# Stick-breaking attention: sums of the later key blocks built once on GpSimd, replacing the per-block ones matmuls in the remainder accumulation

A Trainium2 kernel in raw Bass, reviewed for correctness before it was run.

## The reference

~~~python
import jax, jax.numpy as jnp
from jax import lax
import numpy as np
D_MODEL = 1024
BATCH = 1
SEQ = 512
DEPTH = 2
ATT_HEAD_DIM = 64
ATT_DIM = D_MODEL // 2
ATT_HEADS = ATT_DIM // ATT_HEAD_DIM
Q_BLOCK = 128
CONV_DIM = D_MODEL // 2
CONV_WIDTH = 3
POOL_WINDOWS = (2, 4, 8, 16)
N_POOL_GROUPS = len(POOL_WINDOWS)
POOL_DIM = D_MODEL // 2
POOL_GROUP_DIM = POOL_DIM // N_POOL_GROUPS
N_BRANCHES = 3
BRANCH_DIM = D_MODEL // 2
IN_COLS = 3 * ATT_DIM + 3 * CONV_DIM + POOL_DIM + N_BRANCHES * D_MODEL
PEER_HEADS = 8
N_KEYS = 128
N_EXPERTS = N_KEYS * N_KEYS
PEER_QUERY_DIM = 256
PEER_HALF_DIM = PEER_QUERY_DIM // 2
PEER_TOPK = 16
PEER_TOKEN_CHUNK = 128
PLE_DIM = 256
RMS_EPS = 1e-6
kernel_name = "hybrid_stickbreak_conv_pool_peer"
def rmsnorm(x, g):
    xf = x.astype(jnp.float32)
    y = xf * lax.rsqrt(jnp.mean(xf * xf, axis=-1, keepdims=True) + RMS_EPS)
    return (y * g.astype(jnp.float32)).astype(x.dtype)
def stick_breaking_attention(q, k, v):
    b, h, s, dh = q.shape
    nb = s // Q_BLOCK
    scale = dh ** -0.5
    q_blocks = q.reshape(b, h, nb, Q_BLOCK, dh).transpose(2, 0, 1, 3, 4)
    k_pos = jnp.arange(s)
    def block(args):
        blk, q_blk = args
        q_pos = blk * Q_BLOCK + jnp.arange(Q_BLOCK)
        mask = k_pos[None, :] < q_pos[:, None]
        z = jnp.einsum('bhqd,bhkd->bhqk', q_blk, k).astype(jnp.float32) * scale
        log_beta = jax.nn.log_sigmoid(z)
        log_stay = jnp.where(mask, jax.nn.log_sigmoid(-z), 0.0)
        log_remain = lax.cumsum(log_stay, axis=3, reverse=True) - log_stay
        w = jnp.where(mask, jnp.exp(log_beta + log_remain), 0.0)
        return jnp.einsum('bhqk,bhkd->bhqd', w.astype(v.dtype), v)
    out = lax.map(block, (jnp.arange(nb), q_blocks))
    return out.transpose(1, 2, 0, 3, 4).reshape(b, h, s, dh)
def causal_short_conv(u, w):
    s = u.shape[1]
    up = jnp.pad(u, ((0, 0), (CONV_WIDTH - 1, 0), (0, 0)))
    return sum(w[j] * up[:, j:j + s] for j in range(CONV_WIDTH))
def causal_pool_mixer(u, pool_w):
    s = u.shape[1]
    pos = jnp.arange(s)
    outs = []
    for gi, win in enumerate(POOL_WINDOWS):
        ug = u[..., gi * POOL_GROUP_DIM:(gi + 1) * POOL_GROUP_DIM].astype(jnp.float32)
        cs = jnp.cumsum(ug, axis=1)
        shifted = jnp.pad(cs, ((0, 0), (win, 0), (0, 0)))[:, :s]
        count = jnp.minimum(pos + 1, win).astype(jnp.float32)
        pooled = (cs - shifted) / count[None, :, None] - ug
        outs.append(jnp.einsum('bsc,cd->bsd', pooled.astype(u.dtype), pool_w[gi]))
    return jnp.concatenate(outs, axis=-1)
def peer_ffn(xn, w_query, sub_keys, expert_u, expert_v):
    b, s, d = xn.shape
    q = jnp.einsum('bsd,dn->bsn', xn, w_query).reshape(b, s, PEER_HEADS, 2, PEER_HALF_DIM)
    scores = jnp.einsum('bshpc,hpkc->bshpk', q, sub_keys).astype(jnp.float32)
    half_vals, half_idx = lax.top_k(scores, PEER_TOPK)
    cand_vals = (half_vals[..., 0, :, None] + half_vals[..., 1, None, :]).reshape(
        b, s, PEER_HEADS, PEER_TOPK * PEER_TOPK)
    cand_idx = (half_idx[..., 0, :, None] * N_KEYS + half_idx[..., 1, None, :]).reshape(
        b, s, PEER_HEADS, PEER_TOPK * PEER_TOPK)
    top_vals, top_pos = lax.top_k(cand_vals, PEER_TOPK)
    expert_idx = jnp.take_along_axis(cand_idx, top_pos, axis=-1)
    gates = jax.nn.softmax(top_vals, axis=-1)
    n_chunks = (b * s) // PEER_TOKEN_CHUNK
    n_sel = PEER_HEADS * PEER_TOPK
    xc = xn.reshape(n_chunks, PEER_TOKEN_CHUNK, d)
    ic = expert_idx.reshape(n_chunks, PEER_TOKEN_CHUNK, n_sel)
    gc = gates.reshape(n_chunks, PEER_TOKEN_CHUNK, n_sel).astype(xn.dtype)
    def chunk(args):
        x_t, i_t, g_t = args
        u = jnp.take(expert_u, i_t, axis=0)
        act = jax.nn.gelu(jnp.einsum('ted,td->te', u, x_t)) * g_t
        return jnp.einsum('te,ted->td', act, jnp.take(expert_v, i_t, axis=0))
    return lax.map(chunk, (xc, ic, gc)).reshape(b, s, d)
def setup_inputs(seed: int = 0) -> dict:
    key = jax.random.key(seed)
    ks = jax.random.split(key, 20)
    def nrm(k, shape, scale):
        return jax.random.normal(k, shape, jnp.float32) * scale
    return {
        "x": nrm(ks[0], (BATCH, SEQ, D_MODEL), 1.0),
        "p": nrm(ks[1], (DEPTH, BATCH, SEQ, PLE_DIM), 1.0),
        "norm_mix": 1.0 + nrm(ks[2], (DEPTH, D_MODEL), 0.02),
        "w_in": nrm(ks[3], (DEPTH, D_MODEL, IN_COLS), D_MODEL ** -0.5),
        "q_norm": 1.0 + nrm(ks[4], (DEPTH, ATT_HEAD_DIM), 0.02),
        "k_norm": 1.0 + nrm(ks[5], (DEPTH, ATT_HEAD_DIM), 0.02),
        "conv_w": nrm(ks[6], (DEPTH, CONV_WIDTH, CONV_DIM), CONV_WIDTH ** -0.5),
        "pool_w": nrm(ks[7], (DEPTH, N_POOL_GROUPS, POOL_GROUP_DIM, POOL_GROUP_DIM), POOL_GROUP_DIM ** -0.5),
        "pool_scale": 1.0 + nrm(ks[8], (DEPTH, POOL_DIM), 0.02),
        "w_branch": nrm(ks[9], (DEPTH, N_BRANCHES, BRANCH_DIM, D_MODEL), BRANCH_DIM ** -0.5),
        "w_out": nrm(ks[10], (DEPTH, D_MODEL, D_MODEL), D_MODEL ** -0.5),
        "norm_ffn": 1.0 + nrm(ks[11], (DEPTH, D_MODEL), 0.02),
        "w_query": nrm(ks[12], (DEPTH, D_MODEL, PEER_HEADS * PEER_QUERY_DIM), D_MODEL ** -0.5),
        "sub_keys": nrm(ks[13], (DEPTH, PEER_HEADS, 2, N_KEYS, PEER_HALF_DIM), PEER_HALF_DIM ** -0.5),
        "expert_u": nrm(ks[14], (DEPTH, N_EXPERTS, D_MODEL), D_MODEL ** -0.5),
        "expert_v": nrm(ks[15], (DEPTH, N_EXPERTS, D_MODEL), PEER_HEADS ** -0.5),
        "norm_ple": 1.0 + nrm(ks[16], (DEPTH, D_MODEL), 0.02),
        "w_ple_gate": nrm(ks[17], (DEPTH, D_MODEL, D_MODEL), D_MODEL ** -0.5),
        "w_ple_proj": nrm(ks[18], (DEPTH, PLE_DIM, D_MODEL), PLE_DIM ** -0.5),
    }
def reference(x, p, norm_mix, w_in, q_norm, k_norm, conv_w, pool_w, pool_scale, w_branch,
              w_out, norm_ffn, w_query, sub_keys, expert_u, expert_v, norm_ple,
              w_ple_gate, w_ple_proj):
    b, s, _ = x.shape
    splits = np.cumsum([ATT_DIM, ATT_DIM, ATT_DIM, CONV_DIM, CONV_DIM, CONV_DIM, POOL_DIM])
    h = x
    for i in range(DEPTH):
        xn = rmsnorm(h, norm_mix[i])
        proj = jnp.einsum('bsd,dn->bsn', xn, w_in[i])
        q, k, v, cb, cc, cu, pu, gate_logits = jnp.split(proj, splits, axis=-1)
        def heads(t):
            return t.reshape(b, s, ATT_HEADS, ATT_HEAD_DIM).transpose(0, 2, 1, 3)
        qh = rmsnorm(heads(q), q_norm[i])
        kh = rmsnorm(heads(k), k_norm[i])
        att = stick_breaking_attention(qh, kh, heads(v))
        att = att.transpose(0, 2, 1, 3).reshape(b, s, ATT_DIM)
        conv = cb * causal_short_conv(cc * cu, conv_w[i])
        pool = causal_pool_mixer(pu, pool_w[i]) * pool_scale[i]
        branches = jnp.stack([att, conv, pool], axis=2)
        branch_d = jnp.einsum('bsjc,jcd->bsjd', branches, w_branch[i])
        gates = jax.nn.sigmoid(gate_logits.reshape(b, s, N_BRANCHES, D_MODEL))
        mixed = jnp.sum(gates * branch_d, axis=2)
        h = h + jnp.einsum('bsd,de->bse', mixed, w_out[i])
        h = h + peer_ffn(rmsnorm(h, norm_ffn[i]), w_query[i], sub_keys[i], expert_u[i], expert_v[i])
        ple_gate = jax.nn.sigmoid(jnp.einsum('bsd,de->bse', rmsnorm(h, norm_ple[i]), w_ple_gate[i]))
        h = h + ple_gate * jnp.einsum('bsr,rd->bsd', p[i], w_ple_proj[i])
    return h
_drawn_inputs = setup_inputs
def setup_inputs(seed=0):
    import zlib
    import numpy as np
    out = dict(_drawn_inputs(seed))
    spreads = {}
    factors = {'q_norm': 4.365, 'k_norm': 4.07, 'pool_scale': 2.696, 'norm_ple': 32.829}
    for name, (base, spread) in spreads.items():
        noise = np.random.default_rng([zlib.crc32(name.encode()), seed]).standard_normal(out[name].shape)
        drawn = base * np.exp(spread * noise) if base else spread * noise
        out[name] = __import__('jax').numpy.asarray(drawn.astype(out[name].dtype))
    for name, factor in factors.items():
        out[name] = (out[name] * factor).astype(out[name].dtype)
    return out
~~~

## The kernel before

This version passed the check below.

Parts that the change does not touch are left out, as marked.

~~~python
import concourse.bass as bass
from concourse import mybir
from contextlib import ExitStack, contextmanager
P = 128
D, SEQ, DEPTH = 1024, 512, 2
DC = D // P
DH, SCALE_ROOT = 64, 8.0
NBLK = SEQ // P
PAIRS = 4
GROUPS = 4
NB = 3
HP, NK, TOPK = 16, 128, 16
PH = HP // 2
SLOTS = PH * TOPK
EPS = 1e-6
RING, RAW, AHEAD = 8, 4, 4
EG = 4
NG = NK // EG
MT = 3
M = MT * P
N_MIX = 0
N_GATE = N_MIX + 8 * PAIRS
N_BR = N_GATE + NB * DC
N_OUT = N_BR + NB * DC // 2
N_QRY = N_OUT + DC
N_U = N_QRY + HP
N_V = N_U + NK
N_PT = N_V + NK
N_PLE = N_PT + 4
T = N_PLE + DC
assert T % RING == 0 and N_U % RING == 4 and N_V % RING == 4
EARLY = 15
LAST_E = 2 * (EARLY - 1)
X_ODD = N_U + EARLY * EG
X_END = X_ODD + 12 * (EARLY - 1)
assert X_END + 7 * EG == N_PT and NG == 2 * EARLY + 2
TURNS = ((12, 8), (12, 19), (9, 29))
HOT_E, POOL_E, LOOP_E, LAST_T = 36, 100, 100, 116
V_MIX = 0
V_BR = V_MIX + 8 * PAIRS
V_OUT = V_BR + NB * DC
V_QRY = V_OUT + DC
V_PA = V_QRY + HP
V_ADD = V_PA + DC // 2
V_PB = V_ADD + DC
V_ALL = V_PB + DC // 2
A_U = NB * DC
A_PLE = A_U + NK
A_ALL = A_PLE + DC
assert V_ALL % 4 == 0
C_GAIN = 0
C_QG = C_GAIN + DEPTH * 3 * DC
C_KG = C_QG + DEPTH
C_CW = C_KG + DEPTH
C_PS = C_CW + DEPTH * GROUPS * 3
C_WIN = C_PS + DEPTH * GROUPS
C_CNT = C_WIN + GROUPS
C_EPS = C_CNT + GROUPS * 16
C_QEPS = C_EPS + 1
NVEC = C_QEPS + 1
TB = 32
NTB = M // TB
QUADS = M // 4
HOT_END = HOT_E + 4 * NTB
HALF_Q = QUADS // 2
assert TB // 4 == DC and HOT_E + 2 * NTB == EARLY * EG and HOT_END < LOOP_E
DVE_LAYER, DVE_PAIR, DVE_TURN = 197, 11, 2
LOWEST = -3.0e38
class Steps:
    def __init__(self, eng, sem, passed):
        self.eng, self.sem, self.base, self.k, self.passed = eng, sem, 0, 0, passed
    def link(self, ins, apart=False):
        self.k += 1
        ins.then_inc(self.sem, 1)
# ... lines 75 to 85 left out
def trunk_kernel(nc, xT, stream, keys, vec, out):
    f32, f32r, u32 = mybir.dt.float32, mybir.dt.float32r, mybir.dt.uint32
    ALU, ACT, AX = mybir.AluOpType, mybir.ActivationFunctionType, mybir.AxisListType
    gate_table = nc.dram_tensor("gate_table", (NTB, P, NK * TB), f32, kind="Internal").ap()
    early = nc.dram_tensor("early", (P, NK, SEQ), f32, kind="Internal").ap()
# ... lines 91 to 98 left out
    KB = 1024
# ... lines 100 to 107 left out
    negones = sb("negones", o_c + 2048, [P, P])
    tri_r = sb("tri_r", o_c + 1536, [P, P], f32r)
    ones_r = sb("ones_r", o_c + 2048, [P, P], f32r)
    iota = sb("iota", o_c + 2560, [P, NK])
    vt = sb("vt", o_c + 3072, [P, NVEC])
    tailcol = sb("tailcol", o_c + 3712, [P, 1])
    tile0 = sb("tile0", o_c + 3744, [P, 1])
    raw = [sb(f"raw{i}", o_raw + 4 * KB * i, [P, 1024]) for i in range(RAW)]
    hi = [sb(f"hi{i}", o_ring + 8 * KB * i, [P, 1024], f32r) for i in range(RING)]
    lo = [sb(f"lo{i}", o_ring + 8 * KB * i + 4 * KB, [P, 1024], f32r) for i in range(RING)]
    xh = sb("xh", o_x, [P, DC, SEQ], f32r)
    xl = sb("xl", o_x + 16 * KB, [P, DC, SEQ], f32r)
    brh = sb("brh", o_x, [P, 2, GROUPS, SEQ], f32r)
    brl = sb("brl", o_x + 16 * KB, [P, 2, GROUPS, SEQ], f32r)
    sq = sb("sq", o_t + 39 * KB, [P, 2, SEQ])
    sqs = sb("sqs", o_t + 36 * KB, [P, SEQ])
    xt = sb("xt", o_t + 4 * KB, [P, 2, SEQ])
    rs = sb("rs", o_t + 8 * KB, [P, SEQ])
    attE = sb("attE", o_r, [P, NBLK, SEQ])
    attS = sb("attS", o_r + 8 * KB, [P, NBLK, SEQ])
    attW = sb("attW", o_r, [P, NBLK, SEQ])
    attSh = sb("attSh", o_r + 16 * KB, [P, NBLK, SEQ], f32r)
    attSl = sb("attSl", o_r + 8 * KB, [P, NBLK, SEQ], f32r)
    qb = sb("qb", o_r + 24 * KB, [P, SEQ])
    kb = sb("kb", o_r + 26 * KB, [P, SEQ])
    vb = sb("vb", o_r + 28 * KB, [P, NBLK, P])
    vT = sb("vT", o_r + 30 * KB, [P, SEQ])
    qrs = sb("qrs", o_t, [P, SEQ])
    ksq = sb("ksq", o_t + 2 * KB, [P, SEQ])
    ccb = sb("ccb", o_t + 4 * KB, [P, SEQ])
    uc = sb("uc", o_t + 6 * KB, [P, 2 + SEQ])
    pw = sb("pw", o_t + 8256, [P, 5, 16 + SEQ])
    pfirst = sb("pfirst", o_t + 8256 + 10560, [P, 16])
    pv = sb("pv", o_t, [P, SEQ])
    ph = sb("ph", o_r + 30 * KB, [P, SEQ], f32r)
    pl = sb("pl", o_t + 2 * KB, [P, SEQ], f32r)
    BR = sb("BR", o_b, [P, NB, GROUPS, SEQ])
    G3 = sb("G3", o_r, [P, NB, DC, SEQ])
    mh = sb("mh", o_r + 16 * KB, [P, DC, SEQ], f32r)
    ml = sb("ml", o_r + 32 * KB, [P, DC, SEQ], f32r)
    keyh = sb("keyh", o_r, [P, HP, NK], f32r)
# ... lines 149 to 152 left out
    SC = sb("SC", o_t, [P, NBLK, HP, NK])
# ... lines 154 to 170 left out
    LB = sb("LB", o_r + 24 * KB, [P, 2, 4, NK])
    RB = sb("RB", o_r + 28 * KB, [P, 2, 4, NK])
# ... lines 173 to 192 left out
    with ctx:
        bank = [ctx.enter_context(nc.psum_tensor(f"bank{i}", [P, SEQ], f32)) for i in range(8)]
        def sem(name):
            return ctx.enter_context(nc.semaphore(name))
# ... lines 197 to 200 left out
        tile_done = sem("tile_done")
        half_out = sem("half_out")
        vout_ready, turned_back = sem("vout_ready"), sem("turned_back")
        tail_ready, axpy_done = sem("tail_ready"), sem("axpy_done")
        h_in, vrow_in = [sem("h_in0"), sem("h_in1")], [sem(f"vrow_in{i}") for i in range(4)]
        v_out = sem("v_out")
        dve_evac = sem("dve_evac")
        act_evac = sem("act_evac")
        const_ready = sem("const_ready")
        passed = sem("passed")
        sq_ready, sq_used, root_ready = sem("sq_ready"), sem("sq_used"), sem("root_ready")
        xt_ready, xh_ready, xl_ready = sem("xt_ready"), sem("xh_ready"), sem("xl_ready")
        ple_added = sem("ple_added")
        qk_sq, qk_ssq, qk_root = sem("qk_sq"), sem("qk_ssq"), sem("qk_root")
        v_turned, v_ready = sem("v_turned"), sem("v_ready")
        z_ready, abs_ready, ln_ready, sp_ready = sem("z_ready"), sem("abs_ready"), sem("ln_ready"), sem("sp_ready")
        sp_masked, arg_ready, w_ready, w_masked = sem("sp_masked"), sem("arg_ready"), sem("w_ready"), sem("w_masked")
        sp_hi, sp_lo, signs_ready = sem("sp_hi"), sem("sp_lo"), sem("signs_ready")
        pv_ready, pv_taken = sem("pv_ready"), sem("pv_taken")
        pooled, pooled_hi, pooled_lo = sem("pooled"), sem("pooled_hi"), sem("pooled_lo")
        br_hi, br_lo, mix_ready, mix_hi, mix_lo = sem("br_hi"), sem("br_lo"), sem("mix_ready"), sem("mix_hi"), sem("mix_lo")
        keys_hi, keys_lo, qh_ready, scores_out, sc_ready = sem("keys_hi"), sem("keys_lo"), sem("qh_ready"), sem("scores_out"), sem("sc_ready")
        top_ready, ex_ready, slots_ready, turned, tabs_ready = sem("top_ready"), sem("ex_ready"), sem("slots_ready"), sem("turned"), sem("tabs_ready")
        hot_ready = sem("hot_ready")
        hot_used = sem("hot_used")
        staged = sem("staged")
        table_out = [sem("table_out0"), sem("table_out1")]
        gate_in = [sem("gate_in0"), sem("gate_in1")]
        early_in, early_out = [sem("early_in0"), sem("early_in1")], [sem("early_out0"), sem("early_out1")]
        a_ready, ah_ready, al_ready = sem("a_ready"), sem("ah_ready"), sem("al_ready")
        exp_ready, dve_step, pool_step = sem("exp_ready"), sem("dve_step"), sem("pool_step")
        block = ctx.enter_context(nc.Block())
        def apart(eng):
            eng.sem_inc(passed, 1)
        def number(l, k, i=0):
            return l * T + i * 8 + k, l * (T // RAW) + i * 2 + k // RAW
        def width(k):
            k = k % T
            return P if k < N_GATE and k % 8 == 7 else SEQ if k in (N_PT, N_PT + 1) else 1024
        @block.sync
        def _(sp):
# ... lines 242 to 265 left out
        def _(pool):
# ... lines 267 to 270 left out
            steps.link(pool.iota(iota[:, :], [[1, NK]], base=0, channel_multiplier=0,
                                 allow_small_or_imprecise_dtypes=True))
            steps.link(pool.iota(tailcol[:, :], [[1, 1]], base=M, channel_multiplier=1,
                                 allow_small_or_imprecise_dtypes=True))
            for r in (0, DH):
                steps.link(pool.memset(headones[r:r + DH, r:r + DH], 1.0))
            steps.link(pool.affine_select(out=ident[:, :], in_=ones[:, :], compare_op=ALU.is_equal, fill=0.0,
                                          base=0, pattern=[[-1, P]], channel_multiplier=1))
            pool.affine_select(out=negtri[:, :], in_=negones[:, :], compare_op=ALU.is_ge, fill=0.0,
                               base=0, pattern=[[-1, P]], channel_multiplier=1).then_inc(const_ready, 1)
            def keep_later(buf, sb_, done):
                d = buf[:, sb_, sb_ * P:(sb_ + 1) * P]
                pool.affine_select(out=d, in_=d, compare_op=ALU.is_gt, fill=0.0,
                                   base=0, pattern=[[1, P]], channel_multiplier=-1).then_inc(done, 1)
            with pool.Fori(0, DEPTH) as l:
                with pool.Fori(0, 2 * PAIRS) as h:
                    a = l * (8 * PAIRS) + h * 4
                    for i, s in enumerate(reversed(range(NBLK))):
                        pool.wait_ge(sp_ready, a + i + 1)
                        apart(pool)
                        keep_later(attS, s, sp_masked)
                    for i, s in enumerate(reversed(range(NBLK))):
                        pool.wait_ge(w_ready, a + i + 1)
                        apart(pool)
                        keep_later(attW, s, w_masked)
                def gather_squares(o):
                    pool.wait_ge(sq_ready, o * DC + 2)
                    pool.tensor_tensor(sqs[:, :], sq[:, 0, :], sq[:, 1, :], ALU.add).then_inc(sq_used, 2)
                    for c in range(2, DC - 1):
                        pool.wait_ge(sq_ready, o * DC + c + 1)
                        pool.wait_ge(sq_used, 2 + o * DC + c)
                        pool.tensor_tensor(sqs[:, :], sqs[:, :], sq[:, c % 2, :], ALU.add).then_inc(sq_used, 1)
                gather_squares(l * 3 + 1)
                def split(k, i=0):
                    n = l * T + i * 8 + k
                    pool.wait_ge(hi_split, n + 1)
                    pool.tensor_tensor(lo[k % RING][:, :], raw[k % RAW][:, :], hi[k % RING][:, :].bitcast(f32),
                                       ALU.subtract).then_inc(lo_split, 1)
                pool.wait_ge(lo_split, RAW + l * T + N_U + AHEAD)
                apart(pool)
                with pool.Fori(0, (POOL_E - AHEAD) // 8) as c:
                    for k in range(8):
                        split(N_U + AHEAD + k, c)
                def cells(q):
                    apart(pool)
                    pool.indirect_dma_start(hval[:, q:q + 1], None, early_cells,
                                            bass.IndirectOffsetOnAxis(tail_h[:, q:q + 1], 0)).then_inc(h_in[q // 4 % 2], 16)
                def rows(j):
                    if j >= 4:
                        pool.wait_ge(axpy_done, l * SLOTS + (j - 2))
                    apart(pool)
                    pool.indirect_dma_start(vrow[j % 4][:, :], None, stream_rows,
                                            bass.IndirectOffsetOnAxis(tail_v[:, j:j + 1], 0)).then_inc(vrow_in[j % 4], 16)
# ... lines 324 to 335 left out
        def _(act):
# ... lines 337 to 344 left out
            def split(l, k, i=0):
# ... lines 346 to 348 left out
                act.wait_ge(tile_done, n + 1)
                act.activation(hi[k % RING][:, 0:w], raw[k % RAW][:, 0:w], ACT.Copy).then_inc(hi_split, 1)
            def square(l, k, c):
                if k == 0:
# ... lines 353 to 359 left out
            def norm(l, k):
# ... lines 361 to 364 left out
                for c in range(DC):
                    act.wait_ge(xt_ready, o * DC + c + 1)
                    act.activation(xh[:, c, :], xt[:, c % 2, :], ACT.Copy).then_inc(xh_ready, 1)
            for z in range(2):
                act.wait_ge(x_in[z], 16)
# ... lines 370 to 373 left out
            act.wait_ge(const_ready, 1)
            act.activation(tri_r[:, :], negtri[:, :], ACT.Copy).then_inc(signs_ready, 1)
            act.activation(ones_r[:, :], negones[:, :], ACT.Copy).then_inc(signs_ready, 1)
            act.wait_ge(vec_in, 16)
            with act.Fori(0, DEPTH) as l:
                norm(l, 0)
                with act.Fori(0, PAIRS) as b:
                    n0 = l * T + b * 8 + RING
                    s2 = l * (2 * PAIRS) + b * 2
                    act.wait_ge(tile_done, n0 + 1)
                    act.activation(ksq[:, :], bank[0][:, :], ACT.Square).then_inc(qk_sq, 1)
                    split(l, 4, b)
                    act.wait_ge(qk_ssq, s2 + 1)
                    act.activation(qrs[:, :], bank[2][:, :], ACT.Sqrt, bias=vt[:, C_QEPS:C_QEPS + 1])\
                       .then_inc(qk_root, 1)
                    act.wait_ge(tile_done, n0 + 2)
                    act.activation(ksq[:, :], bank[1][:, :], ACT.Square).then_inc(qk_sq, 1)
                    split(l, 5, b)
                    act.wait_ge(qk_ssq, s2 + 2)
                    act.activation(ksq[:, :], bank[3][:, :], ACT.Sqrt, scale=1.0 / DH, bias=vt[:, C_EPS:C_EPS + 1])\
                       .then_inc(qk_root, 1)
                    act.preload_act_table_set("natural_log_exp_and_others")
                    split(l, 6, b)
                    for h in range(2):
                        a = (s2 + h) * 4
                        for i, s in enumerate(reversed(range(NBLK))):
                            act.wait_ge(abs_ready, a + i + 1)
                            act.activation(attE[:, s, s * P:SEQ], attE[:, s, s * P:SEQ], ACT.Exp, scale=-1.0)\
                               .then_inc(exp_ready, 1)
                        for i, s in enumerate(reversed(range(NBLK))):
                            act.wait_ge(exp_ready, a + i + 1)
                            act.activation(attE[:, s, s * P:SEQ], attE[:, s, s * P:SEQ], ACT.Ln, bias=1.0)\
                               .then_inc(ln_ready, 1)
                        for i, s in enumerate(reversed(range(NBLK))):
                            act.wait_ge(sp_masked, a + i + 1)
                            act.activation(attSh[:, s, s * P:SEQ], attS[:, s, s * P:SEQ], ACT.Copy).then_inc(sp_hi, 1)
                        split(l, 7 if h == 0 else 9, b)
                        if h:
                            act.wait_ge(pooled, l * PAIRS + b + 1)
                            act.activation(ph[:, :], pv[:, :], ACT.Copy).then_inc(pooled_hi, 1)
                        for i, s in enumerate(reversed(range(NBLK))):
                            act.wait_ge(arg_ready, a + i + 1)
                            act.activation(attW[:, s, s * P:SEQ], bank[4 + s][:, s * P:SEQ], ACT.Exp)\
                               .then_inc(w_ready, 1)
                        split(l, 8 if h == 0 else 10, b)
                    split(l, 11, b)
                act.wait_ge(dve_evac, 4 + l * V_ALL + V_BR)
                apart(act)
                with act.Fori(0, NB) as j:
                    for m in range(DC):
                        act.wait_ge(tile_done, RING + l * T + N_GATE + j * 8 + m + 1)
                        act.activation(G3[:, bass.ds(j, 1), m, :].rearrange("p a t -> p (a t)"), bank[4 + m % 2][:, :],
                                       ACT.Sigmoid).then_inc(act_evac, 1)
                        split(l, N_GATE + m + AHEAD, j)
                for j in range(NB):
                    if j < 2:
                        act.wait_ge(tile_done, RING + l * T + N_BR)
                    else:
                        act.wait_ge(tile_done, RING + l * T + N_BR + DC // 2)
                    for c in range(GROUPS):
                        act.activation(brh[:, j % 2, c, :], BR[:, j, c, :], ACT.Copy).then_inc(br_hi, 1)
                    if j > 0:
                        for k in range(DC // 2):
                            split(l, N_BR + (j - 1) * (DC // 2) + k + AHEAD)
                for m in range(DC):
                    if m % 2 == 0:
                        split(l, N_BR + DC + m // 2 + AHEAD)
                    act.wait_ge(mix_ready, l * DC + m + 1)
                    act.activation(mh[:, m, :], G3[:, 0, m, :], ACT.Copy).then_inc(mix_hi, 1)
                for m in range(DC):
                    split(l, N_OUT + m + AHEAD)
# ... lines 445 to 449 left out
                act.wait_ge(keys_in, l * 16 + 16)
                act.activation(keyh[:, :, :], keyraw[:, :, :], ACT.Copy).then_inc(keys_hi, 1)
                def take_scores(l, i, k):
                    act.wait_ge(scores_out, l * HP + i * 8 + k + 1)
# ... lines 454 to 456 left out
                with act.Fori(0, HP // 8) as i:
                    for k in range(8):
                        act.wait_ge(tile_done, RING + l * T + N_QRY + i * 8 + k + 1)
                        act.activation(qh[:, k % 2, :], bank[k % 2][:, :], ACT.Copy).then_inc(qh_ready, 1)
                        split(l, N_QRY + k + AHEAD, i)
                        if k:
# ... lines 463 to 479 left out
                def exponents(c):
                    act.wait_ge(top_ready, l * NBLK + c + 1)
                    act.activation(ex[:, :, :], ex[:, :, :], ACT.Exp).then_inc(ex_ready, 1)
                for e in range(HOT_E):
# ... lines 484 to 489 left out
                for part, row in enumerate((even(HOT_E), odd(EARLY * EG))):
                    with act.Fori(0, NTB // 4) as i:
                        for b in range(2):
                            act.wait_ge(table_out[b], l * (NTB * 8) + i * 16 + (part * NTB * 4 + 16))
                            for z in range(4):
                                for q in range(2):
# ... lines 496 to 501 left out
                                dense_gelu(N_U + HOT_E + part * 2 * NTB + e, i * 16 + (row + even(e)), i)
                            act.wait_ge(staged, 2 + l * QUADS + i * 16 + (part * HALF_Q + b * 8 + 8))
                            act.dma_start(gate_table[bass.ds(i * 2 + (part * NTB // 2 + b), 1), :, :]
                                          .rearrange("a p n -> (a p) n"),
# ... lines 506 to 518 left out
                def high(g, u):
                    act.wait_ge(a_ready, l * NG + g + 1)
                    act.activation(ah[:, u, :, :], af[:, :, :], ACT.Copy).then_inc(ah_ready, 1)
                for e in range(LAST_T, NK):
                    dense_gelu(N_U + e, e)
# ... lines 524 to 533 left out
                apart(act)
                def period(i, z, prep=True, ahead=True):
                    k0 = N_V + z * EG + AHEAD
                    split(l, k0, i)
# ... lines 538 to 569 left out
        def _(dve):
# ... lines 571 to 577 left out
            def split(l, k, i=0):
# ... lines 579 to 581 left out
                dve.tensor_tensor(lo[k % RING][:, 0:w], raw[k % RAW][:, 0:w],
                                  hi[k % RING][:, 0:w].bitcast(f32), ALU.subtract).then_inc(lo_split, 1)
            def inverse(l, k):
                dve.wait_ge(root_ready, l * 3 + k + 1)
# ... lines 586 to 610 left out
            with steps.loop(DEPTH, DVE_LAYER) as l:
                inverse(l, 0)
                norm(l, 0)
                dve.memset(uc[:, 0:2], 0.0)
                link(dve.memset(pw[:, :, 0:16], 0.0), True)
                with steps.loop(PAIRS, DVE_PAIR) as b:
                    n0 = l * T + b * 8 + RING
                    s1 = l * PAIRS + b
                    split(l, 4, b)
                    def taken(n):
                        dve.wait_ge(dve_evac, 4 + l * V_ALL + b * 8 + n)
                    dve.wait_ge(qk_root, s1 * 2 + 1)
                    link(dve.reciprocal(qrs[:, :], qrs[:, :]))
                    dve.scalar_tensor_tensor(qb[:, :], bank[0][:, :], vt[:, bass.ds(l + C_QG, 1)], qrs[:, :],
# ... lines 625 to 627 left out
                    dve.tensor_copy(vT[:, :], bank[4][:, :]).then_inc(dve_evac, 1)
                    dve.wait_ge(qk_root, s1 * 2 + 2)
                    link(dve.reciprocal(ksq[:, :], ksq[:, :]))
                    dve.scalar_tensor_tensor(kb[:, :], bank[1][:, :], vt[:, bass.ds(l + C_KG, 1)], ksq[:, :],
                                             ALU.mult, ALU.mult).then_inc(dve_evac, 1)
                    def softplus(h, meanwhile):
                        a = s1 * 8 + h * 4
                        for i, s in enumerate(reversed(range(NBLK))):
                            dve.wait_ge(z_ready, a + i + 1)
                            dve.tensor_scalar(attE[:, s, s * P:SEQ].bitcast(u32), bank[4 + s][:, s * P:SEQ].bitcast(u32),
                                              0x7FFFFFFF, None, ALU.bitwise_and).then_inc(abs_ready, 1)
                        if meanwhile is not None:
                            meanwhile()
                        for i, s in enumerate(reversed(range(NBLK))):
                            dve.wait_ge(ln_ready, a + i + 1)
                            dve.scalar_tensor_tensor(attS[:, s, s * P:SEQ], bank[4 + s][:, s * P:SEQ], 0.0,
                                                     attE[:, s, s * P:SEQ], ALU.max, ALU.add).then_inc(sp_ready, 1)
                        for i, s in enumerate(reversed(range(NBLK))):
                            dve.wait_ge(sp_hi, a + i + 1)
                            dve.tensor_tensor(attSl[:, s, s * P:SEQ], attS[:, s, s * P:SEQ],
                                              attSh[:, s, s * P:SEQ].bitcast(f32), ALU.subtract).then_inc(sp_lo, 1)
                    def turn_v():
                        dve.wait_ge(v_turned, s1 + 1)
                        dve.tensor_copy(vb[:, :, :].rearrange("p s c -> p (s c)"), bank[2][:, :]).then_inc(v_ready, 1)
                        split(l, 6, b)
                    def pool_tokens():
                        taken(4)
                        for w in range(GROUPS):
                            link(dve.tensor_tensor(pw[:, w + 1, 16:], pw[:, w, 16:], pw[:, w, 16 - (1 << w):16 + SEQ - (1 << w)],
                                                   ALU.add))
                        total = pw[:, bass.ds(b + 1, 1), :].rearrange("p a t -> p (a t)")
                        link(dve.scalar_tensor_tensor(pv[:, :], total[:, 16:], vt[:, bass.ds(b + C_WIN, 1)], pw[:, 0, 16:],
                                                      ALU.mult, ALU.subtract))
                        link(dve.tensor_tensor(pfirst[:, :], total[:, 16:32], vt[:, bass.ds(b * 16 + C_CNT, 16)], ALU.mult))
                        dve.tensor_tensor(pv[:, 0:16], pfirst[:, :], pw[:, 0, 16:32], ALU.subtract).then_inc(pooled, 1)
                    softplus(0, turn_v)
                    dve.wait_ge(tile_done, n0 + 4)
                    dve.tensor_copy(pw[:, 0, 16:], bank[0][:, :]).then_inc(dve_evac, 1)
                    split(l, 7, b)
                    dve.wait_ge(tile_done, n0 + 5)
# ... lines 668 to 671 left out
                    split(l, 9, b)
                    dve.wait_ge(pooled_hi, s1 + 1)
                    dve.tensor_tensor(pl[:, :], pv[:, :], ph[:, :].bitcast(f32), ALU.subtract).then_inc(pooled_lo, 1)
                    taken(5)
                    dve.wait_ge(tile_done, n0 + 6)
# ... lines 677 to 686 left out
                    dve.tensor_tensor(y, bank[1][:, :], y, ALU.mult).then_inc(dve_evac, 1)
                    dve.wait_ge(pv_ready, s1 + 1)
                    dve.tensor_copy(BR[:, 0, bass.ds(b, 1), :].rearrange("p a t -> p (a t)"), bank[3][:, :])\
                       .then_inc(pv_taken, 1)
# ... lines 691 to 703 left out
                def mixed_low(m):
                    dve.wait_ge(mix_hi, l * DC + m + 1)
                    dve.tensor_tensor(ml[:, m, :], G3[:, 0, m, :], mh[:, m, :].bitcast(f32), ALU.subtract).then_inc(mix_lo, 1)
                branch_low(0)
                for j in range(NB):
                    for m in range(DC):
# ... lines 710 to 721 left out
                        if j:
# ... lines 723 to 726 left out
                            else:
                                add.then_inc(mix_ready, 1)
                                if m:
                                    mixed_low(m - 1)
                mixed_low(DC - 1)
                for m in range(DC):
                    dve.wait_ge(tile_done, RING + l * T + N_OUT + m + 1)
                    dve.tensor_tensor(hT[:, m, :], hT[:, m, :], bank[m % 2][:, :], ALU.add).then_inc(dve_evac, 1)
                    split(l, N_OUT + m + AHEAD)
                inverse(l, 1)
                norm(l, 1)
                dve.wait_ge(keys_hi, l + 1)
                dve.tensor_tensor(keyl[:, :, :], keyraw[:, :, :], keyh[:, :, :].bitcast(f32), ALU.subtract).then_inc(keys_lo, 1)
                with dve.Fori(0, HP // 8) as i:
                    for k in range(8):
# ... lines 742 to 749 left out
                def select(c):
# ... lines 751 to 780 left out
                    for z, eq in ((0, eqi), (1, eqj)):
# ... lines 782 to 785 left out
                        link(dve.tensor_reduce(slot3[:, z, :, :], eq[:, :, :, :], AX.X, ALU.add))
                    dve.wait_ge(ex_ready, l * NBLK + c + 1)
                    link(dve.tensor_reduce(ssum[:, 0, :], ex[:, :, :], AX.X, ALU.add))
                    link(dve.reciprocal(ssum[:, 1, :], ssum[:, 0, :]))
# ... lines 790 to 838 left out
                def low(g, u):
                    dve.wait_ge(ah_ready, l * NG + g + 1)
                    dve.tensor_tensor(al[:, u, :, :], af[:, :, :], ah[:, u, :, :].bitcast(f32), ALU.subtract)\
                       .then_inc(al_ready, 1)
                def period(i, z, prep=True):
                    k0 = N_V + z * EG + AHEAD
                    if prep:
# ... lines 846 to 850 left out
                    for r in range(4):
                        dve.wait_ge(vrow_in[r], l * (SLOTS * 4) + i * 32 + (z * 16 + 16))
                        dve.wait_ge(axpy_done, l * SLOTS + i * 8 + (z * 4 + r + 1))
                        dve.scalar_tensor_tensor(acc[:, :], vrow[r][:, :], aval[:, z, r:r + 1], acc[:, :],
                                                 ALU.mult, ALU.add).then_inc(axpy_done, 1)
                        split(l, k0 + r, i)
                        if prep and r == 1:
# ... lines 858 to 877 left out
                def project(m):
                    if m < DC - 1:
                        dve.wait_ge(v_out, l * (DC - 1) + m + 1)
                    else:
                        dve.wait_ge(tile_done, RING + l * T + N_PLE)
                    dve.tensor_copy(pj[:, m, :], bank[(6 if m < DC // 2 else 4) + m % 2][:, :]).then_inc(dve_evac, 1)
                for m in range(DC // 2):
                    project(m)
                    split(l, N_PT + m + AHEAD)
                for c in range(DC):
                    dve.wait_ge(turned_back, l * DC + c + 1)
                    dve.tensor_tensor(hT[:, c, :], hT[:, c, :], bank[c % 4][:, :], ALU.add).then_inc(dve_evac, 1)
                project(DC // 2)
                inverse(l, 2)
# ... lines 892 to 894 left out
                for m in range(DC):
                    dve.wait_ge(act_evac, 2 + l * A_ALL + A_PLE + m + 1)
                    link(dve.tensor_tensor(pj[:, m, :], pj[:, m, :], ge[:, m % 2, :], ALU.mult))
                    dve.tensor_tensor(hT[:, m, :], hT[:, m, :], pj[:, m, :], ALU.add).then_inc(ple_added, 1)
                    split(l, N_PLE + m + AHEAD)
        @block.tensor
        def _(pe):
# ... lines 902 to 919 left out
            def norm_sum(l, k, c):
                pe.wait_ge(sq_ready, (l * 3 + k) * DC + c + 1)
                pe.matmul(bank[6][:, :], ones[:, :], sq[:, c % 2, :], start=c == 0, stop=c == DC - 1,
                          skip_group_check=True).then_inc(sq_used, 1)
            def last_sums(o):
                pe.wait_ge(sq_used, 2 + o * DC + DC - 1)
                pe.matmul(bank[6][:, :], ones[:, :], sqs[:, :], start=True, stop=False, skip_group_check=True)
                pe.wait_ge(sq_ready, o * DC + DC)
                pe.matmul(bank[6][:, :], ones[:, :], sq[:, 1, :], start=False, stop=True,
                          skip_group_check=True).then_inc(sq_used, 1)
            for c in range(DC):
                norm_sum(0, 0, c)
            pe.wait_ge(signs_ready, 2)
            with pe.Fori(0, DEPTH) as l:
                with pe.Fori(0, PAIRS) as b:
                    s1 = l * PAIRS + b
                    v0 = l * V_ALL + b * 8
                    def taken(n):
                        pe.wait_ge(dve_evac, v0 + 4 + n)
                    def mix(k, to, half=None):
                        dense(l, k, bank[to][:, :], (xh, xl), b, (xl_ready, l * 3 * DC) if k == 0 else None, half)
                    def ssq(z):
                        pe.wait_ge(qk_sq, s1 * 2 + z + 1)
                        pe.matmul(bank[2 + z][:, :], headones[:, :], ksq[:, :], start=True, stop=True).then_inc(qk_ssq, 1)
                    def scores(h):
                        r = h * DH
                        for s in reversed(range(NBLK)):
                            pe.matmul(bank[4 + s][:, s * P:SEQ], kb[r:r + DH, s * P:(s + 1) * P], qb[r:r + DH, s * P:SEQ],
                                      start=True, stop=True, skip_group_check=True).then_inc(z_ready, 1)
                    def remain(h):
                        a = s1 * 8 + h * 4
                        for i, s in enumerate(reversed(range(NBLK))):
                            pe.wait_ge(sp_lo, a + i + 1)
                            for j in range(s, NBLK):
                                for part in (attSh, attSl):
                                    ins = pe.matmul(bank[4 + s][:, j * P:SEQ], (tri_r if j == s else ones_r)[:, :],
                                                    part[:, j, j * P:SEQ], start=False, stop=True, skip_group_check=True)
                            ins.then_inc(arg_ready, 1)
                    def weigh(h):
                        r = h * DH
                        pe.wait_ge(w_masked, s1 * 8 + h * 4 + 4)
                        for s in range(NBLK):
                            ins = pe.matmul(bank[3][r:r + DH, s * P:SEQ], vb[:, s, r:r + DH], attW[:, s, s * P:SEQ],
                                            start=s == 0, stop=s == NBLK - 1, skip_group_check=True)
                        return ins
                    taken(-1)
                    mix(0, 0)
                    taken(0)
                    mix(1, 1)
                    ssq(0)
                    mix(2, 4, 0)
                    pe.wait_ge(pv_taken, s1 + 1)
                    ssq(1)
                    mix(2, 4, 1)
                    taken(1)
                    mix(3, 0)
                    taken(3)
                    scores(0)
                    for s in range(NBLK):
                        ins = pe.transpose(bank[2][:, s * P:(s + 1) * P], vT[:, s * P:(s + 1) * P], ident[:, :])
                    ins.then_inc(v_turned, 1)
# ... lines 981 to 983 left out
                    mix(5, 0, 0)
                    pe.wait_ge(v_ready, s1 + 1)
                    weigh(0)
                    scores(1)
# ... lines 988 to 991 left out
                    mix(6, 1, 1)
                    pe.wait_ge(pooled_lo, s1 + 1)
                    pe.wait_ge(lo_split, RAW + l * T + b * 8 + 8)
                    three(bank[2][:, :], (7, 0), ph[:, :], pl[:, :], True, True).then_inc(tile_done, 1)
                    weigh(1).then_inc(pv_ready, 1)
                with pe.Fori(0, NB) as j:
# ... lines 998 to 1000 left out
                for j in range(NB):
                    for m in range(DC):
# ... lines 1003 to 1006 left out
                        for c in range(GROUPS):
                            if m == 0:
                                pe.wait_ge(br_lo, (l * NB + j) * GROUPS + c + 1)
                            ins = three(bank[m % 2][:, :], (k % RING, (m % 2 * GROUPS + c) * P), brh[:, j % 2, c, :],
                                        brl[:, j % 2, c, :], c == 0, c == GROUPS - 1)
                        ins.then_inc(tile_done if m % 2 else half_out, 1)
                for m in range(DC):
                    pe.wait_ge(dve_evac, 4 + l * V_ALL + V_OUT + m - 1)
# ... lines 1015 to 1074 left out
                experts(LAST_T, NK - LAST_T)
                def values(i, z, first=False, last=False):
                    pe.wait_ge(al_ready, l * NG + i * 2 + z + 1)
                    for k in range(EG):
# ... lines 1079 to 1155 left out
def kernel(**inputs):
# ... lines 1157 to 1178 left out
    aps = [nc.dram_tensor(f"in_{k}", v.shape, mybir.dt.from_np(v.dtype), kind="ExternalInput").ap() for k, v in ins.items()]
    out = nc.dram_tensor("out_0", (P, DC, SEQ), mybir.dt.float32, kind="ExternalOutput").ap()
# ... lines 1181 to 1185 left out
~~~

## The change

The remainder term for key block s needs a triangular sum inside the block plus a full sum over every later block, and the kernel paid a split pair of ones matmuls for each later block. The change has GpSimd add the masked softplus blocks into `laterS[1]` (blocks 2 and 3) and `laterS[0]` (blocks 1 to 3). ScalarE and VectorE split these sums into float32r high and low parts, and TensorE then needs one ones pair for each of blocks 0 and 1. The new buffers occupy the unused left parts of `attE` and `attSh`, so no extra SBUF is taken.

~~~diff
--- before.py
+++ after.py
@@ -126,8 +126,11 @@
     attE = sb("attE", o_r, [P, NBLK, SEQ])
     attS = sb("attS", o_r + 8 * KB, [P, NBLK, SEQ])
     attW = sb("attW", o_r, [P, NBLK, SEQ])
     attSh = sb("attSh", o_r + 16 * KB, [P, NBLK, SEQ], f32r)
+    laterS = [sb("laterS0", o_r + 6 * KB, [P, 384]), sb("laterS1", o_r + 4 * KB, [P, 256])]
+    laterH = [sb("laterH0", o_r + 22 * KB, [P, 384], f32r), sb("laterH1", o_r + 20 * KB, [P, 256], f32r)]
+    laterL = [sb("laterL0", o_r + 6 * KB, [P, 384], f32r), sb("laterL1", o_r + 4 * KB, [P, 256], f32r)]
     attSl = sb("attSl", o_r + 8 * KB, [P, NBLK, SEQ], f32r)
     qb = sb("qb", o_r + 24 * KB, [P, SEQ])
     kb = sb("kb", o_r + 26 * KB, [P, SEQ])
     vb = sb("vb", o_r + 28 * KB, [P, NBLK, P])
@@ -215,8 +218,9 @@
         v_turned, v_ready = sem("v_turned"), sem("v_ready")
         z_ready, abs_ready, ln_ready, sp_ready = sem("z_ready"), sem("abs_ready"), sem("ln_ready"), sem("sp_ready")
         sp_masked, arg_ready, w_ready, w_masked = sem("sp_masked"), sem("arg_ready"), sem("w_ready"), sem("w_masked")
         sp_hi, sp_lo, signs_ready = sem("sp_hi"), sem("sp_lo"), sem("signs_ready")
+        later_ready, later_hi, later_lo = sem("later_ready"), sem("later_hi"), sem("later_lo")
         pv_ready, pv_taken = sem("pv_ready"), sem("pv_taken")
         pooled, pooled_hi, pooled_lo = sem("pooled"), sem("pooled_hi"), sem("pooled_lo")
         br_hi, br_lo, mix_ready, mix_hi, mix_lo = sem("br_hi"), sem("br_lo"), sem("mix_ready"), sem("mix_hi"), sem("mix_lo")
         keys_hi, keys_lo, qh_ready, scores_out, sc_ready = sem("keys_hi"), sem("keys_lo"), sem("qh_ready"), sem("scores_out"), sem("sc_ready")
@@ -288,8 +292,18 @@
                     for i, s in enumerate(reversed(range(NBLK))):
                         pool.wait_ge(sp_ready, a + i + 1)
                         apart(pool)
                         keep_later(attS, s, sp_masked)
+                    r = l * (4 * PAIRS) + h * 2
+                    pool.wait_ge(sp_masked, a + 3)
+                    apart(pool)
+                    pool.tensor_copy(laterS[1][:, 0:P], attS[:, 2, 2 * P:3 * P])
+                    pool.tensor_tensor(laterS[1][:, P:2 * P], attS[:, 2, 3 * P:SEQ], attS[:, 3, 3 * P:SEQ], ALU.add)\
+                        .then_inc(later_ready, 1)
+                    pool.tensor_copy(laterS[0][:, 0:P], attS[:, 1, P:2 * P])
+                    pool.wait_ge(later_ready, r + 1)
+                    pool.tensor_tensor(laterS[0][:, P:3 * P], attS[:, 1, 2 * P:SEQ], laterS[1][:, :], ALU.add)\
+                        .then_inc(later_ready, 1)
                     for i, s in enumerate(reversed(range(NBLK))):
                         pool.wait_ge(w_ready, a + i + 1)
                         apart(pool)
                         keep_later(attW, s, w_masked)
@@ -406,8 +420,11 @@
                                .then_inc(ln_ready, 1)
                         for i, s in enumerate(reversed(range(NBLK))):
                             act.wait_ge(sp_masked, a + i + 1)
                             act.activation(attSh[:, s, s * P:SEQ], attS[:, s, s * P:SEQ], ACT.Copy).then_inc(sp_hi, 1)
+                        for i in range(2):
+                            act.wait_ge(later_ready, (s2 + h) * 2 + i + 1)
+                            act.activation(laterH[1 - i][:, :], laterS[1 - i][:, :], ACT.Copy).then_inc(later_hi, 1)
                         split(l, 7 if h == 0 else 9, b)
                         if h:
                             act.wait_ge(pooled, l * PAIRS + b + 1)
                             act.activation(ph[:, :], pv[:, :], ACT.Copy).then_inc(pooled_hi, 1)
@@ -643,10 +660,16 @@
                             dve.scalar_tensor_tensor(attS[:, s, s * P:SEQ], bank[4 + s][:, s * P:SEQ], 0.0,
                                                      attE[:, s, s * P:SEQ], ALU.max, ALU.add).then_inc(sp_ready, 1)
                         for i, s in enumerate(reversed(range(NBLK))):
                             dve.wait_ge(sp_hi, a + i + 1)
+                            if s:
+                                dve.wait_ge(later_ready, s1 * 4 + h * 2 + (2 if s == 1 else 1))
                             dve.tensor_tensor(attSl[:, s, s * P:SEQ], attS[:, s, s * P:SEQ],
                                               attSh[:, s, s * P:SEQ].bitcast(f32), ALU.subtract).then_inc(sp_lo, 1)
+                        for i in range(2):
+                            dve.wait_ge(later_hi, s1 * 4 + h * 2 + i + 1)
+                            dve.tensor_tensor(laterL[1 - i][:, :], laterS[1 - i][:, :], laterH[1 - i][:, :].bitcast(f32),
+                                              ALU.subtract).then_inc(later_lo, 1)
                     def turn_v():
                         dve.wait_ge(v_turned, s1 + 1)
                         dve.tensor_copy(vb[:, :, :].rearrange("p s c -> p (s c)"), bank[2][:, :]).then_inc(v_ready, 1)
                         split(l, 6, b)
@@ -949,12 +972,20 @@
                     def remain(h):
                         a = s1 * 8 + h * 4
                         for i, s in enumerate(reversed(range(NBLK))):
                             pe.wait_ge(sp_lo, a + i + 1)
-                            for j in range(s, NBLK):
+                            for part in (attSh, attSl):
+                                ins = pe.matmul(bank[4 + s][:, s * P:SEQ], tri_r[:, :], part[:, s, s * P:SEQ],
+                                                start=False, stop=True, skip_group_check=True)
+                            if s == 2:
                                 for part in (attSh, attSl):
-                                    ins = pe.matmul(bank[4 + s][:, j * P:SEQ], (tri_r if j == s else ones_r)[:, :],
-                                                    part[:, j, j * P:SEQ], start=False, stop=True, skip_group_check=True)
+                                    ins = pe.matmul(bank[4 + s][:, 3 * P:SEQ], ones_r[:, :], part[:, 3, 3 * P:SEQ],
+                                                    start=False, stop=True, skip_group_check=True)
+                            if s < 2:
+                                pe.wait_ge(later_lo, s1 * 4 + h * 2 + 2 - s)
+                                for part in (laterH, laterL):
+                                    ins = pe.matmul(bank[4 + s][:, (s + 1) * P:SEQ], ones_r[:, :], part[s][:, :],
+                                                    start=False, stop=True, skip_group_check=True)
                             ins.then_inc(arg_ready, 1)
                     def weigh(h):
                         r = h * DH
                         pe.wait_ge(w_masked, s1 * 8 + h * 4 + 4)
~~~

## The check

The check is the build for the chip, then a run in the instruction-level simulator with its race detector on. The run must end, and the outputs must be finite and agree with the reference within bounds. The ways it can end:

A. it passes
B. a data race: two accesses to the same memory (SBUF, PSUM or DRAM) that nothing orders, a PSUM bank conflict among them
C. a semaphore race: a wait that different increments can meet, or an increment or clear that is not ordered with a wait and can change what the wait sees
D. deadlock or hang: instructions wait on each other for ever, whether the build finds the cycle, the simulator stops, or the run times out
E. NaN or inf turns up in an output or on the way
F. wrong values: finite, but they differ from the reference by more than the check allows
G. a read of memory that was never written or still holds another tile's data, or an access out of bounds
H. the build refuses the kernel: no space, an operand or instruction that the hardware rules do not allow, or a check of the builder such as low-precision accumulation
I. the chip stops the program with an error

## The review, before the run

**Placement.** `attE` block 3 spans `o_r` + 6..8 KB, and only columns 384:512 (7.5..8 KB) are used. `laterS0` and `laterL0` take 6..7.5 KB. Block 2 spans 4..6 KB with 5..6 KB used, and `laterS1` takes 4..5 KB. `laterH0` (22..23.5 KB) and `laterH1` (20..21 KB) sit in the same gaps of `attSh`. `attW` shares `attE`'s address and touches only `s * P:SEQ`. There is no byte overlap with live data.

**Algebra.** The old loop added ones times `attS[j]` on columns `j*P:SEQ` for each j > s.
- s=1: `laterS[1]` is block 2 on 256:384, then block 2 + block 3 on 384:512. It is added to `bank[5][:, 256:512]`, 256 columns on each side.
- s=0: `laterS[0]` is block 1 on 128:256, then block 1 + `laterS[1]` on 256:512. It is added to `bank[4][:, 128:512]`, 384 columns.
- s=2 keeps the direct pair, and s=3 has no later block.
- Every target column lies inside the `start=True` range of `scores`, so `start=False` accumulates as before.

**Masking before the sums.** `pool.wait_ge(sp_masked, a + 3)` covers blocks 3, 2 and 1, which are the only blocks read. Block 0 is the fourth increment and is not needed.

**Counts.** There are two increments per head, sixteen per layer.
- GpSimd: `l*16 + h*2` with h in 0..7.
- ScalarE: `(s2 + h) * 2` = `l*16 + b*4 + h*2`.
- VectorE and TensorE: `s1*4 + h*2`, the same number.
- `later_lo` is met at +1 for s=1 and +2 for s=0. This matches VectorE producing `laterL[1]` first.

**In-place overwrite of `attS` by `attSl`.** GpSimd now also reads `attS`. VectorE waits for `later_ready` +1 before blocks 3 and 2, and +2 before block 1. Block 0 has no new reader.

**In-place overwrite of `laterS` by `laterL`.** The second GpSimd add reads `laterS[1]`. VectorE has already passed `later_ready` +2 at s=1, and `later_hi` covers ScalarE's read.

**Least trusted place.** The two `pool.tensor_copy` calls carry no increment. The second add reads `laterS[1][:, 0:P]` after waiting only on the first add's increment, and ScalarE relies on the second add's increment for `laterS[0][:, 0:P]`. This holds if GpSimd instructions complete in order. By the Trainium skill's page "GPSIMD Engine Reference", each core takes its instructions in turn and an instruction completes when all eight cores are done. The producer and the reader also use the same partitions. The passing kernel already depended on in-order GpSimd increments: ScalarE waits `sp_masked` at `a + i + 1` while several `affine_select` instructions may be in flight. VectorE's unlinked `dve.memset(uc[:, 0:2], 0.0)` before a linked one uses the same idiom.

**Reuse by the next head.** GpSimd rewrites `laterS` only after the next head's `sp_ready`. That follows `z_ready` from `scores`, which TensorE issues after `remain` and `weigh` of the previous head. ScalarE's `laterH` write inherits the same chain through `later_ready`. `G3` overwrites the region only after the `dve_evac` and `tile_done` waits that follow the pair loop. In the next layer the first write is behind `sp_ready` again.

**Deadlock.** VectorE issues all four `sp_ready` before it waits on `later_ready`. GpSimd's sums need nothing after that. ScalarE issues `later_hi` before its next `split`. TensorE's `later_lo` wait depends on none of its own later work. No cycle was found.

**Rules and uninitialised reads.** GpSimd touches only SBUF, and both halves of each sum are written before any read. `laterH` and `laterL` are produced as float32r exactly like `attSh` and `attSl`. No `link` was added, so `DVE_PAIR` stays right.

**Numerics.** The sum is made in fp32 and then split high/low, with an error of the same order as before. A top-k near-tie could move slightly, as with any reordering of sums.

Chances: A 87%, B 5%, C 1%, D 2%, E 0.5%, F 2%, G 1%, H 1%, I 0.5%.
Forecast: A

## The result

The version passed the check. It also gave the right result on a Trainium2 chip.

## An earlier try

An earlier version of this change read memory that it had not written, or went out of bounds:

~~~text
RuntimeError: Attempt to read data for sbuf tensor attS_90 (id: 47) accessed memory that's potentially conflicting with
  - attSl_99 (line 98, 
~~~

From that version to this one:

~~~diff
--- before.py
+++ after.py
@@ -289,18 +289,19 @@
             with pool.Fori(0, DEPTH) as l:
                 with pool.Fori(0, 2 * PAIRS) as h:
                     a = l * (8 * PAIRS) + h * 4
                     for i, s in enumerate(reversed(range(NBLK))):
                         pool.wait_ge(sp_ready, a + i + 1)
                         apart(pool)
                         keep_later(attS, s, sp_masked)
                     r = l * (4 * PAIRS) + h * 2
                     pool.wait_ge(sp_masked, a + 3)
+                    apart(pool)
                     pool.tensor_copy(laterS[1][:, 0:P], attS[:, 2, 2 * P:3 * P])
                     pool.tensor_tensor(laterS[1][:, P:2 * P], attS[:, 2, 3 * P:SEQ], attS[:, 3, 3 * P:SEQ], ALU.add)\
                         .then_inc(later_ready, 1)
                     pool.tensor_copy(laterS[0][:, 0:P], attS[:, 1, P:2 * P])
                     pool.wait_ge(later_ready, r + 1)
                     pool.tensor_tensor(laterS[0][:, P:3 * P], attS[:, 1, 2 * P:SEQ], laterS[1][:, :], ALU.add)\
                         .then_inc(later_ready, 1)
                     for i, s in enumerate(reversed(range(NBLK))):
                         pool.wait_ge(w_ready, a + i + 1)
@@ -654,18 +655,20 @@
                                               0x7FFFFFFF, None, ALU.bitwise_and).then_inc(abs_ready, 1)
                         if meanwhile is not None:
                             meanwhile()
                         for i, s in enumerate(reversed(range(NBLK))):
                             dve.wait_ge(ln_ready, a + i + 1)
                             dve.scalar_tensor_tensor(attS[:, s, s * P:SEQ], bank[4 + s][:, s * P:SEQ], 0.0,
                                                      attE[:, s, s * P:SEQ], ALU.max, ALU.add).then_inc(sp_ready, 1)
                         for i, s in enumerate(reversed(range(NBLK))):
                             dve.wait_ge(sp_hi, a + i + 1)
+                            if s:
+                                dve.wait_ge(later_ready, s1 * 4 + h * 2 + (2 if s == 1 else 1))
                             dve.tensor_tensor(attSl[:, s, s * P:SEQ], attS[:, s, s * P:SEQ],
                                               attSh[:, s, s * P:SEQ].bitcast(f32), ALU.subtract).then_inc(sp_lo, 1)
                         for i in range(2):
                             dve.wait_ge(later_hi, s1 * 4 + h * 2 + i + 1)
                             dve.tensor_tensor(laterL[1 - i][:, :], laterS[1 - i][:, :], laterH[1 - i][:, :].bitcast(f32),
                                               ALU.subtract).then_inc(later_lo, 1)
                     def turn_v():
                         dve.wait_ge(v_turned, s1 + 1)
                         dve.tensor_copy(vb[:, :, :].rearrange("p s c -> p (s c)"), bank[2][:, :]).then_inc(v_ready, 1)
~~~

## Which parts matter

Each of these was run through the same check:

- the change without its part at lines 292 to 292 (from `for i, s in enumerate(reversed(range(NBLK))):`) of the kernel before: deadlocked ("DeadlockException: Deadlock detected! / simulate(): machine quiescent with 11 timeline(s) still parked — deadlock: /   core 0 I-13682: parked on SemWait { wait: SyncWait { sync_type: semaphore, id: 110, ant_name: Some("lo_split"), wait_mode: sem_ge_reg, wait_value: None, wait_reg: Some("SP_tmp_211") }, receive_overhead_ns: 0 }")
- the change without its part at lines 953 to 956 (from `for j in range(s, NBLK):`) of the kernel before: passed the check

## Why

The riskiest place is the storage that is used twice. `attSl` lies at the address of `attS` (`o_r + 8 * KB`), so each VectorE subtract replaces a masked block by its low part. The change gives those blocks a new reader, GpSimd.

The order comes from `dve.wait_ge(later_ready, s1 * 4 + h * 2 + (2 if s == 1 else 1))`. GpSimd's first increment follows its reads of blocks 2 and 3, and its second follows its reads of block 1. VectorE waits for the first before blocks 3 and 2 and for the second before block 1. Block 0 has no new reader.

The earlier try had no such wait, and the tool reported a read of `attS_90` "potentially conflicting with" `attSl_99`. The part of the message that is printed names no engine. GpSimd's sums are the only new reads of `attS`, and this wait is what orders them, so it is the likely cure. The same step also added `apart(pool)`. The two were not run separately, so what `apart(pool)` contributes is open.

The run without the GpSimd part shows that the new waits bind. In code order, VectorE posts four `sp_ready`, waits for `sp_hi`, then waits for `later_ready` before its first subtract. ScalarE posts four `sp_hi`, then waits for `later_ready` before `split(l, 7 ...)`. GpSimd, the only producer, should increment after `keep_later` and before its `w_ready` waits.

With that part removed, `later_ready` stays at 0. VectorE and ScalarE stop, no `sp_lo` reaches TensorE's `remain`, and VectorE's later splits are never reached. The printed line shows SP parked on `lo_split`, which fits as a consequence. The other parked timelines are not printed.

Counts agree on every trip: `l * (4 * PAIRS) + h * 2` on GpSimd equals `s1 * 4 + h * 2` and `(s2 + h) * 2` elsewhere. TensorE's `2 - s` gives +1 for s=1 and +2 for s=0, matching VectorE's production of `laterL[1]` first. With +1 for both, s=0 could read `laterL[0]` too early (not run).

`pool.wait_ge(sp_masked, a + 3)` covers blocks 3, 2 and 1. With `a + 2`, no semaphore wait for block 1's mask would stand before the second `pool.tensor_copy`, which reads it, only the order of GpSimd's own instructions (not run).

`laterL` also lies on `laterS`. VectorE reaches it after `later_ready` +2, so the second GpSimd add has read `laterS[1]`, and `later_hi` shows that ScalarE has read it.

The next head rewrites `laterS` only after a new `sp_ready`, hence a new `z_ready`. In TensorE's order `scores(1)` follows `weigh(0)`. `weigh` needs `w_masked`, which needs `w_ready`, which needs the `arg_ready` that `remain` posts. So the matmuls that read `laterL` come first, although the call of `remain` stands in lines left out.

The gaps hold: block 3 of `attE` uses only 7.5..8 KB, and `laterS0` ends at 7.5 KB. Block 2 uses 5..6 KB, and `laterS1` ends at 5 KB. The `attSh` gaps repeat this 16 KB higher.

The run without the TensorE part also passed. The new sums therefore do no harm when nothing uses them, and the old loop and the new one both stay within the bounds. That run says nothing about the speed or the exact difference of the two forms.

## On a chip

The version gave the right result on a Trainium2 chip, so one chip run backs the simulator here. The Trainium skill's "GPSIMD Engine Reference" says that consecutive GpSimd instructions are no barrier between cores. In this code the first unmarked `pool.tensor_copy` and the add that reads its result use the same partitions, so each core reads what it wrote itself. The second copy's result is read by ScalarE and VectorE, behind the second add's increment; that rests on each core taking the copy before the add.

## The review in hindsight

The forecast was right. The step that decided it was the paragraph on the in-place overwrite of `attS`: it took GpSimd as a new reader and matched VectorE's `later_ready` thresholds block by block. The earlier try failed on exactly that pair of tensors, `attS` and `attSl`.

The review has two weak spots. It never mentions the new `apart(pool)` ahead of the unmarked copies, although the earlier try lacked that line as well; whether it matters alone was not run.

It also supports the unmarked GpSimd copies by VectorE's `dve.memset(uc[:, 0:2], 0.0)`. Another engine's idiom says nothing about GpSimd. The argument that each core takes its instructions in turn and an instruction completes when all eight cores are done, which the review also gives, is the one that carries: here the waited `later_ready` increment of a later add covers the copy before it.

The reuse argument, "which TensorE issues after `remain` and `weigh`", states an order for `remain` whose call is left out. The chain through `w_masked`, `w_ready` and `arg_ready` proves it from visible lines.

## What to carry to other kernels

When a new engine starts to read a buffer that another engine later overwrites under a second name, the overwrite must be ordered after the new reads, here by a wait; the earlier try here lacked that wait and was refused. List every tensor at the same address and check each overwrite against all readers, old and new. Check also that the producer's increments do not depend on anything behind the new wait, since with the producer missing the machine stopped and the printed wait was on a different semaphore, `lo_split`.
